# A change to a kernel

A Trainium2 kernel in Tile. Each change is traced through the code before it is run; then its result is given, and at the end why.

## The inputs

From the reference program:

~~~python
D_MODEL = 1024
BATCH = 1
SEQ = 2048
DEPTH = 1
PLE_DIM = 256
MIX_WIDTH = D_MODEL
GDN_WIDTH = MIX_WIDTH // 2
HGRN_WIDTH = MIX_WIDTH - GDN_WIDTH
HEAD_DIM = 128
GDN_HEADS = GDN_WIDTH // HEAD_DIM
HGRN_HEADS = HGRN_WIDTH // HEAD_DIM
CONV_WIDTH = 4
GDN_CHUNK = 64
HGRN_CHUNK = 16
D_FF = 4 * D_MODEL
EPS = 1e-6
OFF_GDN_QKV = 0
OFF_GDN_Z = OFF_GDN_QKV + 3 * GDN_WIDTH
OFF_GDN_A = OFF_GDN_Z + GDN_WIDTH
OFF_GDN_B = OFF_GDN_A + GDN_HEADS
OFF_HG_F = OFF_GDN_B + GDN_HEADS
OFF_HG_I = OFF_HG_F + HGRN_WIDTH
OFF_HG_Q = OFF_HG_I + HGRN_WIDTH
OFF_HG_G = OFF_HG_Q + HGRN_WIDTH
IN_COLS = OFF_HG_G + HGRN_WIDTH
kernel_name = 'hymba_gdn_hgrn2_sandwich_ple'
_drawn_inputs = setup_inputs
def setup_inputs(seed: int = 0) -> dict:
    key = jax.random.key(seed)
    ks = jax.random.split(key, 20)
    f32 = jnp.float32
    nrm = lambda k, shape, scale: scale * jax.random.normal(k, shape, f32)
    gain = lambda k, shape: 1.0 + 0.02 * jax.random.normal(k, shape, f32)
    return {
        'x': jax.random.normal(ks[0], (BATCH, SEQ, D_MODEL), f32),
        'p': jax.random.normal(ks[1], (DEPTH, BATCH, SEQ, PLE_DIM), f32),
        'pre_mix_norm': gain(ks[2], (DEPTH, D_MODEL)),
        'w_in': nrm(ks[3], (DEPTH, D_MODEL, IN_COLS), D_MODEL ** -0.5),
        'gdn_conv': nrm(ks[4], (DEPTH, CONV_WIDTH, 3 * GDN_WIDTH), CONV_WIDTH ** -0.5),
        'gdn_a_log': jnp.log(jax.random.uniform(ks[5], (DEPTH, GDN_HEADS), f32, 1.0, 16.0)),
        'gdn_dt_bias': nrm(ks[6], (DEPTH, GDN_HEADS), 0.1),
        'gdn_norm': gain(ks[7], (DEPTH, HEAD_DIM)),
        'hgrn_lb_logits': nrm(ks[8], (DEPTH, HGRN_WIDTH), 1.0),
        'hgrn_norm': gain(ks[9], (DEPTH, HEAD_DIM)),
        'w_out': nrm(ks[10], (DEPTH, MIX_WIDTH, D_MODEL), MIX_WIDTH ** -0.5),
        'post_mix_norm': gain(ks[11], (DEPTH, D_MODEL)),
        'pre_mlp_norm': gain(ks[12], (DEPTH, D_MODEL)),
        'w_mlp_up': nrm(ks[13], (DEPTH, D_MODEL, D_FF), D_MODEL ** -0.5),
        'w_mlp_down': nrm(ks[14], (DEPTH, D_FF, D_MODEL), D_FF ** -0.5),
        'post_mlp_norm': gain(ks[15], (DEPTH, D_MODEL)),
        'w_ple_proj': nrm(ks[16], (DEPTH, PLE_DIM, D_MODEL), PLE_DIM ** -0.5),
        'ple_norm': gain(ks[17], (DEPTH, D_MODEL)),
        'w_ple_gate': nrm(ks[18], (DEPTH, D_MODEL, D_MODEL), D_MODEL ** -0.5),
    }
def setup_inputs(seed=0):
    import zlib
    import numpy as np
    out = dict(_drawn_inputs(seed))
    spreads = {}
    factors = {'gdn_a_log': 4.188,
     'gdn_dt_bias': 8.0,
     'gdn_norm': 21.2,
     'hgrn_norm': 15.867,
     'post_mix_norm': 10.544,
     'pre_mlp_norm': 14.339,
     'post_mlp_norm': 18.501,
     'ple_norm': 36.394}
    for name, (base, spread) in spreads.items():
        noise = np.random.default_rng([zlib.crc32(name.encode()), seed]).standard_normal(out[name].shape)
        drawn = base * np.exp(spread * noise) if base else spread * noise
        out[name] = __import__('jax').numpy.asarray(drawn.astype(out[name].dtype))
    for name, factor in factors.items():
        out[name] = (out[name] * factor).astype(out[name].dtype)
    return out
~~~

## The kernel

This version passes the check below. Parts that the changes do not touch are left out, as marked.

~~~python
from contextlib import ExitStack
from functools import partial
import numpy as np
import concourse.bass as bass
import concourse.tile as tile
from concourse import mybir
from concourse._compat import with_exitstack
F32 = mybir.dt.float32
F32R = mybir.dt.float32r
BF16 = mybir.dt.bfloat16
U32 = mybir.dt.uint32
AF = mybir.ActivationFunctionType
ALU = mybir.AluOpType
AX = mybir.AxisListType
PSUM = bass.MemoryType.PSUM
DRAM = bass.MemoryType.DRAM
P = 128
T = 2048
D = 1024
KD = D // P
QT = 512
NQ = T // QT
NC = QT // P
FF = 4096
PLE = 256
EPS = 1e-6
LEVELS = (1, 2, 4, 8, 16, 32, 64)
SB = 32
NB = P // SB
GR = P // (NC * NB)
GC = SB // GR
R_PREMIX, R_POSTMIX, R_PREMLP, R_POSTMLP, R_PLE = 0, 8, 16, 24, 32
R_GNORM, R_HNORM, R_LB, R_CONV = 40, 41, 42, 46
N_ROWS = R_CONV + 48
C_IDENT, C_NEG, C_UNIT, C_MASK = 0, 1, 2, 3
N_CONST = C_MASK + 2 * len(LEVELS)
OUT_STEPS = (1, 5) + tuple(range(7, 15)) + (15, 25)
MLP_STEPS = (1, 5) + tuple(range(7, 15))
A_STEPS = ((4, 6, 7, 9, 10, 12, 14, 16, 17, 18, 19, 20, 21, 22, 24, 26, 28, 30, 32, 34, 36)
           + tuple(range(38, 50)) + (50, 52, 54, 55, 57, 59))
I_STEPS = (22,)
B_STEPS = (24, 26, 28, 30, 32, 34, 36, 38, 40, 42, 43, 44, 45, 46, 48, 50, 51, 53, 55)
A_LAST = A_STEPS[:14] + (24, 25, 27, 28, 29, 30, 31) + tuple(range(32, 44)) + (44, 46, 48, 49, 51, 53)
B_LAST = (24, 25, 26, 27, 28, 29, 30, 31, 32, 33, 34, 35, 36, 37, 39, 41, 42, 44, 46)
LAST = 44
def constants():
    j = np.arange(P)[:, None]
    i = np.arange(P)[None, :]
    c = np.zeros((P, N_CONST, P), np.float32)
    c[:, C_IDENT] = (i == j)
    c[:, C_NEG] = np.where(j <= i, 0.0, -1e30)
    c[:, C_UNIT] = (i % SB == GC * (j % GR) + i // SB)
    for n, s in enumerate(LEVELS):
# ... lines 54 to 58 left out
def trunk(ctx, tc, x, xT, pT, vecs, w_in, w_ab, gdn_a_log, gdn_dt_bias, w_out, w_up, w_down,
          w_ple, w_gate, consts, out):
    nc = tc.nc
    V, S, G, PE = nc.vector, nc.scalar, nc.gpsimd, nc.tensor
    cp = ctx.enter_context(tc.tile_pool(name="cp", bufs=1))
    ra = ctx.enter_context(tc.tile_pool(name="ra", bufs=10))
    wctx = ctx.enter_context(ExitStack())
    wp = wctx.enter_context(tc.tile_pool(name="wp", bufs=3, side="right"))
    st = ctx.enter_context(tc.tile_pool(name="st", bufs=2))
    sm = ctx.enter_context(tc.tile_pool(name="sm", bufs=3))
    dr = ctx.enter_context(tc.tile_pool(name="dr", bufs=1, space=DRAM))
    pm = ctx.enter_context(tc.tile_pool(name="pm", bufs=2, space=PSUM))
    pp = ctx.enter_context(tc.tile_pool(name="pp", bufs=4, space=PSUM))
    ph = pp
    po = ctx.enter_context(tc.tile_pool(name="po", bufs=2, space=PSUM))
    def bank(name, pool=None):
        return (pool or pm).tile([P, QT], F32, tag="ps", name=name)
    def blk(c):
        return slice(c * P, (c + 1) * P)
    mixers = ctx.enter_context(ExitStack())
    cm = mixers.enter_context(tc.tile_pool(name="cm", bufs=1))
    cst = cm.tile([P, N_CONST, P], F32, name="cst")
    rows = cp.tile([N_ROWS, P], F32, name="rows")
# ... lines 82 to 91 left out
    def col(r):
        return cols[:, r : r + 1]
# ... lines 94 to 100 left out
    def vectors():
        ps = bank("ps_rows", pp)
        PE.transpose(ps[:, :N_ROWS], rows, ident[:N_ROWS, :N_ROWS])
# ... lines 104 to 106 left out
        V.tensor_tensor(lb, lg, lg, ALU.subtract)
# ... lines 108 to 110 left out
        V.tensor_tensor(lb, lb, lb, ALU.subtract)
# ... lines 112 to 121 left out
    V.tensor_copy(ones, one)
    def rsqrt(v):
        G.tensor_tensor(v, v, mhalf, ALU.pow)
    def split(t, eng, raw):
        S.activation(t[:, 0], raw, AF.Copy)
        eng.tensor_tensor(t[:, 1], raw, t[:, 0], ALU.subtract)
    def weights(name, src, k=KD):
        w = wp.tile([P, 2, k, P], F32R, tag="whl", name=f"w_{name}")
        raw = wp.tile([P, k, P], F32, tag="raw", name=f"raw_{name}", bufs=2)
# ... lines 131 to 137 stand in the diff
        cached[key] = c
    def reload(key, name):
        w = wp.tile([P, 2, KD, P], F32R, tag="whl", name=f"w_{name}")
        nc.sync.dma_start(w.bitcast(F32).rearrange("p h k n -> p (h k n)"), cached[key])
        return w
    def gemm(ps, terms):
        n = len(terms)
        for i, (a, b) in enumerate(terms):
            PE.matmul(ps, a, b, start=i == 0, stop=i == n - 1)
    def project(ps, w, xt):
        terms = []
        for k, xk in enumerate(xt):
            terms += [(w[:, 0, k, :], xk[:, 0, :]), (w[:, 0, k, :], xk[:, 1, :]), (w[:, 1, k, :], xk[:, 0, :])]
        gemm(ps, terms)
    def operand(pool, src, name, scale=None, rsb=None, raw=None, stage=None):
        if raw is None:
            raw = stage.tile([P, QT], F32, tag="ld", name=f"raw_{name}", bufs=2)
            nc.sync.dma_start(raw, src)
        if scale is not None:
            V.scalar_tensor_tensor(raw, raw, scale, rsb, ALU.mult, ALU.mult)
        t = pool.tile([P, 2, QT], F32R, tag="ring", name=name)
        split(t, V, raw)
# ... lines 160 to 162 left out
    def split_in_place(t):
        S.activation(t[:, 0], plain(t), AF.Copy)
        V.tensor_tensor(t[:, 1], plain(t), t[:, 0], ALU.subtract)
    def squares(acc, src, k, name, eng=V):
        if acc is None:
            acc = st.tile([P, QT], F32, tag="acc", name=f"acc_{name}", bufs=3)
            S.activation(acc, src, AF.Square)
        else:
            sq = st.tile([P, QT], F32, tag="sq", name=f"sq_{name}_{k}", bufs=1)
            S.activation(sq, src, AF.Square)
            eng.tensor_tensor(acc, acc, sq, ALU.add)
        return acc
    def spread(m, name):
        rd = dr.tile([1, QT], F32, name=f"rd_{name}")
        nc.sync.dma_start(rd.rearrange("o (p n) -> (o p) n", n=NC), m)
        return rd
    def spread_load(rd, name, pool=None, tag="rsb", bufs=2):
        rsb = (pool or st).tile([P, QT], F32, tag=tag, name=f"rsb_{name}", bufs=bufs)
        nc.sync.dma_start(rsb, rd.broadcast_to([P, QT]))
        return rsb
    def row_norm(acc, scale, eps, name):
        out = []
        for _ in norm_steps(acc, scale, eps, name, out.append):
            pass
        return out[0]
    def tok(q):
        return slice(q * QT, (q + 1) * QT)
    mixd = [[dr.tile([P, QT], F32, name=f"mixd{q}_{k}") for k in range(KD)] for q in range(NQ)]
    h1d = [[dr.tile([P, QT], F32, name=f"h1d{q}_{k}") for k in range(KD)] for q in range(NQ)]
    h2d = [[dr.tile([P, QT], F32, name=f"h2d{q}_{k}") for k in range(KD)] for q in range(NQ)]
    ed = [[dr.tile([P, QT], F32, name=f"ed{q}_{k}") for k in range(KD)] for q in range(NQ)]
    ple_r = [None] * NQ
    def norm_steps(acc, scale, eps, name, done, pool=None):
        hl = st.tile([P, 2, QT], F32R, tag="hl", name=f"hl_{name}", bufs=1)
        split(hl, V, acc)
# ... lines 198 to 201 left out
        row = acc[0:1, :]
        S.activation(row, ps[0:1, :], AF.Copy)
        sd = dr.tile([1, QT], F32, name=f"sd_{name}")
        nc.sync.dma_start(sd, row)
# ... lines 206 to 211 left out
        rd = dr.tile([1, QT], F32, name=f"rd_{name}")
        nc.sync.dma_start(rd.rearrange("o (p n) -> (o p) n", n=NC), m)
        done(rd)
    def stage_ple(i, name):
        raw = wp.tile([P, KD, P], F32, tag="raw", name=f"raw_{name}", bufs=2)
        nc.sync.dma_start(raw.rearrange("p (d k) n -> p d k n", k=2),
                          w_ple[4 * i : 4 * i + 4].rearrange("d p k n -> p d k n"))
        def ready(eng):
            w = wp.tile([P, 2, KD, P], F32R, tag="whl", name=f"w_{name}")
            for half in range(2):
                sl = slice(half * KD // 2, (half + 1) * KD // 2)
                split(w[:, :, sl], eng, raw[:, sl])
            return w
        return ready
    def embed_tile(q, d, w, pt, accs, pool, bufs):
# ... lines 227 to 230 left out
        accs[q] = squares(accs[q], ps, d, f"e{q}")
        return lambda: nc.sync.dma_start(ed[q][d], e)
    ctx.enter_context(tc.manual_schedule(engines={mybir.EngineType.PE}))
# ... lines 234 to 239 left out
    def mix_operands(q):
        xin[q] = []
        for k in range(KD):
# ... lines 243 to 245 left out
            xin[q].append(t)
            yield
    clock, agenda = [0], {}
    def tick():
        for gen in agenda.pop(clock[0], ()):
            next(gen, None)
        clock[0] += 1
    with ExitStack() as ectx:
        es = ectx.enter_context(tc.tile_pool(name="es", bufs=1))
        with tc.manual_schedule(engines={mybir.EngineType.SP}):
            ple0 = stage_ple(0, "plea0")
            praw = [es.tile([P, 2, QT], F32, name=f"praw{q}") for q in range(2)]
            nc.sync.dma_start(praw[0], pT[:, tok(0)].rearrange("(k p) t -> p k t", p=P))
            rows4 = x[tok(0), :].rearrange("(p c) d -> p c d", c=NC)
            xs = es.tile([P, NC, D], F32, name="xs")
# ... lines 261 to 263 left out
            nc.sync.dma_start(rows, vecs)
            nc.sync.dma_start(dec[:, 0:1], gdn_a_log.rearrange("o h -> h o"))
            nc.sync.dma_start(dec[:, 1:2], gdn_dt_bias.rearrange("o h -> h o"))
            nc.sync.dma_start(praw[1], pT[:, tok(1)].rearrange("(k p) t -> p k t", p=P))
            ple1 = stage_ple(1, "plea1")
            xraw = es.tile([P, KD, QT], F32, name="xraw")
            for k in range(0, KD, 2):
                nc.sync.dma_start(xraw[:, k : k + 2],
                                  xT[k * P : (k + 2) * P, tok(0)].rearrange("(k p) t -> p k t", p=P))
            nc.sync.dma_start(cst[:, C_NEG:], consts[:, C_NEG:])
            ple = [ple0(V), None]
            pts = [[operand(ra, None, f"pT{q}_{k}", raw=praw[q][:, k]) for k in range(2)] for q in range(1)]
# ... lines 276 to 278 left out
            V.tensor_scalar(ss, ss, 1.0 / D, EPS, ALU.mult, ALU.add)
            rsqrt(ss)
            stores = []
            for d in range(4):
                stores.append(embed_tile(0, d, ple[0], pts[0], accs, es, 6))
                if d == 1:
                    vectors()
            pts.append([operand(ra, None, f"pT1_{k}", raw=praw[1][:, k]) for k in range(2)])
            ple[1] = ple1(V)
            x_r[0] = spread(ss, "x0")
            rsb = spread_load(x_r[0], "x0")
            for d, q in [(d, 1) for d in range(4)] + [(d, q) for d in range(4, KD) for q in range(2)]:
                stores.append(embed_tile(q, d, ple[d // 4], pts[q], accs, es, 6))
                stores.pop(0)()
                if len(xts[0]) < KD:
                    k = len(xts[0])
                    xts[0].append(operand(ra, None, f"xt0_{k}", col(R_PREMIX + k), rsb, raw=xraw[:, k]))
            for f in stores:
                f()
    with mixers as mctx:
        mp = mctx.enter_context(tc.tile_pool(name="mp", bufs=1))
        m2 = mctx.enter_context(tc.tile_pool(name="m2", bufs=2))
        def flat(t):
            return t.rearrange("p a b -> p (a b)")
        def mt(name, tag, bufs=1, shape=(P, NC, P)):
            return mp.tile(list(shape), F32, tag=tag, name=name, bufs=bufs)
# ... lines 305 to 311 left out
        for h in range(8):
            s0 = mp.tile([P, P], F32, tag=f"S{h}", name=f"S{h}_0", bufs=2)
            V.memset(s0, 0.0)
            state[h] = s0
        def x_scale(q):
            ss2 = sm.tile([P, 2, NC], F32, tag="ss2", name=f"ss2_x{q}")
            rows4 = x[tok(q), :].rearrange("(p c) d -> p c d", c=NC)
# ... lines 319 to 326 left out
            V.tensor_scalar(ss, ss, 1.0 / D, EPS, ALU.mult, ALU.add)
# ... lines 328 to 330 left out
        def stage(name, src, k=KD):
            raw = wp.tile([P, k, P], F32, tag="raw", name=f"raw_{name}", bufs=2)
            nc.sync.dma_start(raw, src)
            def ready():
                w = wp.tile([P, 2, k, P], F32R, tag="whl", name=f"w_{name}")
                split(w, G, raw)
                return w
            return ready
        def decays(ps, q):
# ... lines 340 to 351 left out
            for c in range(NC):
                V.tensor_tensor_scan(gb[0:4, blk(c)], one[0:4, :], sp[:, blk(c)], 0.0, ALU.mult, ALU.add)
            gd = dr.tile([4, QT], F32, name=f"gd{q}")
# ... lines 355 to 358 left out
            for c in range(NC):
                PE.transpose(ps[:, c * 36 : (c + 1) * 36], gb[:, blk(c)], ident[:36, :36])
# ... lines 361 to 363 left out
        def silu2(dst, src, name):
            th = m2.tile([P, QT], F32, tag="th", name=f"th_{name}")
            S.activation(th, src, AF.Tanh, scale=0.5)
            V.scalar_tensor_tensor(dst, th, 1.0, src, ALU.add, ALU.mult)
# ... lines 368 to 374 left out
        def conv_silu(ps, j, name, tag, bufs):
            acc = m2.tile([P, QT], F32, tag="tmp", name=f"acc_{name}")
            S.activation(acc, ps, AF.Copy, scale=col(R_CONV + 36 + j))
            for tap in range(3):
                w, d = col(R_CONV + tap * 12 + j), 3 - tap
                V.scalar_tensor_tensor(acc[:, d:], ps[:, : QT - d], w, acc[:, d:], ALU.mult, ALU.add)
            V.tensor_tensor(acc[:, :3], acc[:, :3], bound[:, j, :], ALU.add)
# ... lines 382 to 385 left out
        def turned(src, name, pool=None):
# ... lines 387 to 397 left out
        def finish(q, h, pso, zt, extra, eps, n):
            og = st.tile([P, QT], F32, tag="late", name=f"og_{n}")
            sq = st.tile([P, QT], F32, tag="acc", name=f"osq_{n}", bufs=3)
# ... lines 401 to 404 left out
            rd = []
            yield from norm_steps(sq, 1.0, eps, n, rd.append)
            yield
            rsb = spread_load(rd[0], n)
# ... lines 409 to 411 left out
        def gdn_mixer(q, h, live):
# ... lines 413 to 426 left out
            for c in range(NC):
                V.scalar_tensor_tensor(e[:, c, :], gf[:, c, :], gc[:, c : c + 1], negm, ALU.subtract, ALU.add)
# ... lines 429 to 431 left out
            kT = live.pop("k")
# ... lines 433 to 439 left out
            for c in range(NC):
                junk = m2.tile([P, P], BF16, tag="jk", name=f"jk_{n}_{c}")
                S.activation(junk, psk[:, blk(c)], AF.Square, accum_out=ssk[:, c : c + 1])
                S.activation(ktail[:, c, :], psk[:, blk(c)], AF.Copy, scale=tail[:, c : c + 1])
            V.tensor_scalar(ssk, ssk, 4 * EPS, None, ALU.add)
# ... lines 445 to 452 left out
            qT = live.pop("q")
            q2 = m2.tile([P, QT], F32, tag="q2", name=f"q2_{n}")
            S.activation(q2, qT, AF.Square, scale=(EPS * P) ** 0.5)
            u = mt(f"u_{n}", "u")
            qk = mt(f"qk_{n}", "qk", 2)
            for c in range(0, NC, 2):
                ps = bank(f"kk_{n}_{c}", pp).rearrange("p (a b i) -> p a b i", a=2, b=2)
                for a in range(2):
                    sl = blk(c + a)
# ... lines 462 to 471 left out
            psv = turned(live.pop("v"), f"v{n}", pp)
            vt = mt(f"vt_{n}", "vt", 2)
            S.activation(flat(vt), psv, AF.Copy)
            ud = dr.tile([NC, NB, SB, SB], F32, name=f"ud_{n}")
# ... lines 476 to 491 left out
            xd = dr.tile([NC, NB, SB, SB], F32, name=f"xd_{n}")
# ... lines 493 to 495 left out
            G.memset(xx[:, :, P:], 0.0)
# ... lines 497 to 502 left out
            for lev in (5, 6):
# ... lines 504 to 508 left out
                for c in range(NC):
                    PE.matmul(psp[:, blk(c)], um[lev][:, c, :], xx[:, c, :P], start=True, stop=True)
# ... lines 511 to 523 left out
                else:
                    psd = bank(f"psd_{n}_{lev}", pp)
                    for c in range(NC):
                        PE.matmul(psd[:, blk(c)], pt[:, c, :], xx[:, c, P:], start=True, stop=True)
                    V.tensor_tensor(xx[:, :, P:], xx[:, :, P:], psd.rearrange("p (c n) -> p c n", n=P), ALU.add)
            yield
            pso = bank(f"pso_{n}", po)
            for c in range(NC):
                s = state[h]
                psa = bank(f"psa_{n}_{c}", pp)[:, :P]
                PE.matmul(psa, kg[:, blk(c)], s, start=True, stop=True)
                r = m2.tile([P, P], F32, tag="r", name=f"r_{n}_{c}", bufs=1)
                V.scalar_tensor_tensor(r, vt[:, c, :], inv[:, c : c + 1], psa, ALU.mult, ALU.subtract)
# ... lines 537 to 546 left out
                PE.matmul(pso[:, blk(c)], s, qg[:, blk(c)], start=True, stop=False)
                PE.matmul(pso[:, blk(c)], w, qk[:, c, :], start=False, stop=True)
                state[h] = s2
                yield
            yield from finish(q, h, pso, live.pop("z"), q2, 4 * EPS * EPS * P, n)
        def hgrn_mixer(q, h, live):
            n = f"h{q}_{h}"
            f, k, qq, v, zt = (live.pop(x) for x in "fkqvz")
            att = mt(f"att_{n}", "att")
            ps = bank(f"at_{n}_d", ph)
            for c in range(NC):
                PE.matmul(ps[:, blk(c)], k[:, blk(c)], qq[:, blk(c)], start=True, stop=True)
# ... lines 559 to 562 left out
            for lev, s in enumerate(LEVELS):
# ... lines 564 to 568 left out
                for c in range(NC):
                    odd = qv[:, c * nb // NC : (c + 1) * nb // NC, 1, :]
                    PE.matmul(ps[:, c * P // 2 : (c + 1) * P // 2], k[:, blk(c)], odd, start=True, stop=True)
# ... lines 572 to 585 left out
            pso = bank(f"pso_{n}", po)
            for c in range(NC):
# ... lines 588 to 592 left out
                PE.matmul(pso[:, blk(c)], s, qq[:, blk(c)], start=True, stop=False)
                PE.matmul(pso[:, blk(c)], v[:, c, :], att[:, c, :], start=False, stop=True)
                state[4 + h] = s2
                yield
            yield from finish(q, 4 + h, pso, zt, None, 4 * EPS, n)
# ... lines 598 to 618 left out
        def turn_i(q, h, b):
            n = f"h{q}_{h}"
            v = m2.tile([P, NC, P], F32, tag="v", name=f"v_{n}", bufs=2)
            S.activation(flat(v), turned(b.pop("i"), f"i{n}", ph), AF.Copy)
# ... lines 623 to 633 left out
        def at(t, gen, offsets):
            for o in offsets:
                agenda.setdefault(t + o, []).append(gen)
        def call(t, fn):
# ... lines 638 to 640 left out
            at(t, once(), (0,))
        STEPS = SPT = 3
        for q in range(NQ):
            works.append((f"ab{q}", "ab", w_ab, q, None, None, None, None))
            for h in range(4):
                g, b = {}, {}
                t = SPT * len(works)
                for j, then in KINDS:
                    works.append((f"{j}_{q}_{h}", f"in{j + h}", w_in[j + h], q, h, then, g, b))
                a_steps, b_steps = (A_LAST, B_LAST) if (q, h) == (NQ - 1, 3) else (A_STEPS, B_STEPS)
                at(t, gdn_mixer(q, h, g), a_steps)
                at(t, turn_i(q, h, b), I_STEPS)
                at(t, hgrn_mixer(q, h, b), b_steps)
# ... lines 654 to 658 left out
        def split_work(j):
            if j < len(works):
                split_w[j] = staged.pop(j)() if j in staged else reload(works[j][1], works[j][0])
        def keep_work(j):
            if works[j][3] == 0:
                keep(works[j][1], split_w[j])
        def load_x(q):
            rsb = spread_load(x_r[q], f"x{q}", m2, "rsx", 1)
            xts[q] = []
# ... lines 668 to 674 stand in the diff
            call(per_q * q, boundary)
        for q in range(2):
            at(0, norm_steps(accs[q], 1.0 / D, EPS, f"e{q}", partial(ple_r.__setitem__, q)),
               [4 * q + i for i in (0, 2, 4, 5)])
        with tc.manual_schedule(engines={mybir.EngineType.SP}):
            stage_work(0)
            stage_work(1)
            split_work(0)
            stage_work(2)
            split_work(1)
            for j, (name, key, src, q, h, then, g, b) in enumerate(works):
# ... lines 686 to 689 left out
                w, xt = split_w.pop(j), xts[q]
                terms = []
                for k, xk in enumerate(xt):
                    terms += [(w[:, 0, k, :], xk[:, 0, :]), (w[:, 0, k, :], xk[:, 1, :]), (w[:, 1, k, :], xk[:, 0, :])]
                nt = len(terms)
                for s in range(SPT):
                    for i in range(s * nt // SPT, (s + 1) * nt // SPT):
                        PE.matmul(ps, *terms[i], start=i == 0, stop=i == nt - 1)
                    if s == SPT - 1:
                        if h is None:
                            at(clock[0], decays(ps, q), (0, 2, 3))
# ... lines 701 to 705 left out
            pts = {q: [operand(ra, pT[blk(k), tok(q)], f"pT{q}_{k}", stage=m2) for k in range(2)] for q in qs}
            ple = [w(G) for w in ple]
            fill = [(q, d) for d in range(KD) for q in qs]
            accs, store = {q: None for q in qs}, None
            at(clock[0], mix_operands(0), range(5, 21, 2))
            while clock[0] <= last:
                if fill:
                    q, d = fill.pop(0)
                    new = embed_tile(q, d, ple[d // 4], pts[q], accs, m2, 2)
                    if store:
                        store()
                    store = new
                    if d == KD - 1:
                        at(clock[0], norm_steps(accs[q], 1.0 / D, EPS, f"e{q}", partial(ple_r.__setitem__, q)),
                           [1 + 3 * (q - 2) + i for i in (0, 2, 4, 5)])
                elif store:
                    store()
                    store = None
                tick()
    second.append(ctx.enter_context(tc.tile_pool(name="rb", bufs=18, reuse_waits="tile")))
    f2 = ctx.enter_context(tc.tile_pool(name="f2", bufs=1, reuse_waits="tile"))
    octx = ctx.enter_context(ExitStack())
    tp = octx.enter_context(tc.tile_pool(name="tp", bufs=2, reuse_waits="tile"))
    beat = [0]
    def later(gen, offsets):
        for o in offsets:
            agenda.setdefault(clock[0] + o, []).append(gen)
# ... lines 733 to 737 left out
    def product(ps, w, xt, start=True, stop=True):
        terms = []
        for wk, xk in zip(w, xt):
            terms += [(wk[0], xk[:, 0, :]), (wk[0], xk[:, 1, :]), (wk[1], xk[:, 0, :])]
        n = len(terms)
        for i, (a, b) in enumerate(terms):
# ... lines 744 to 746 left out
    def ytile(name):
        return f2.tile([P, QT], F32, tag="y", name=name, bufs=16)
    def late(src, name):
        t = st.tile([P, QT], F32, tag="late", name=name)
        nc.sync.dma_start(t, src)
        return t
    h1_r = [None] * NQ
    def rstd_steps(acc, scale, eps, name, done, pool=None, home=None):
        hl = st.tile([P, 2, QT], F32R, tag="hl", name=f"hl_{name}", bufs=1)
        split(hl, V, acc)
        yield
        ps = bank(f"nrm_{name}", pool or pp)
        PE.matmul(ps, ones, hl[:, 0, :], start=True, stop=False)
        PE.matmul(ps, ones, hl[:, 1, :], start=False, stop=True)
        r = home() if home else st.tile([P, QT], F32, tag="rsb", name=f"r_{name}", bufs=2)
        t = st.tile([P, QT], F32, tag="sq", name=f"rr_{name}", bufs=1)
        V.tensor_scalar(acc, ps, scale, eps, ALU.mult, ALU.add)
        S.activation(r, acc, AF.Ln)
        S.activation(r, r, AF.Exp, scale=-0.5)
        S.activation(t, r, AF.Square)
        V.tensor_tensor(t, t, acc, ALU.mult)
# ... lines 768 to 800 stand in the diff
    tops = {}
    hnd = {}
    def moving(half, n, k, raw):
        x = next_pool().tile([P, 2, QT], F32R, tag="ring", name=f"t{n}_{half}_{k}")
        split(x, V, raw)
        tops[half][n].append(x)
    def start_operands(half):
        tops[half] = {n: [] for n in ("11", "3", "1", "2", "21", "4", "22")}
    def early_operands():
        start_operands(0)
        for kk in range(KD):
            b = tp.tile([P, QT], F32, tag="stg", name=f"be_{kk}")
            nc.sync.dma_start(b, h1d[0][kk])
            V.scalar_tensor_tensor(b, b, col(R_PREMLP + kk), h1_r[0], ALU.mult, ALU.mult)
            hnd[kk] = dr.tile([P, QT], F32, name=f"hn_{kk}")
# ... lines 816 to 818 left out
    def up_operands(half, rsb, place):
# ... lines 820 to 823 left out
        for k in range(KD // 2):
            n = f"{half}_{k}"
            b11, b21, b12, b22, t3, t2, t4 = place(n)
            for b, s, kk in ((b12(), 1, k), (b22(), 1, k + KD // 2), (b11(), 0, k), (b21(), 0, k + KD // 2)):
# ... lines 828 to 830 left out
                nc.sync.dma_start(b, h1d[qs[s]][kk])
                V.scalar_tensor_tensor(b, b, col(R_PREMLP + kk), rsb[s], ALU.mult, ALU.mult)
# ... lines 833 to 835 left out
            V.tensor_tensor(t3(), b22(), b12(), ALU.subtract)
            V.tensor_tensor(b12(), b12(), b11(), ALU.subtract)
# ... lines 838 to 841 left out
            V.tensor_tensor(t2(), b22(), b12(), ALU.subtract)
# ... lines 843 to 846 left out
            V.tensor_tensor(t4(), b21(), t2(), ALU.subtract)
# ... lines 848 to 850 left out
    def once(make):
        kept = []
        def get():
            if not kept:
                kept.append(make())
            return kept[0]
        return get
    def place_out(n):
        r = [wp.tile([P, KD, P], F32, tag="raw", name=f"b{i}_{n}", bufs=2).rearrange("p (a c) n -> p a (c n)", a=2)
# ... lines 860 to 862 left out
    def place_down(n):
        return [once(lambda i=i: ytile(f"b{i}_{n}")) for i in range(7)]
    order = [(q, d) for q in range(NQ) for d in range(KD)]
    staged, ready = {}, {}
    def stage_out(j):
        if j < len(order) and order[j][0] < RAW:
            raw = wp.tile([P, KD, P], F32, tag="raw", name=f"raw_out{j}", bufs=2)
            nc.sync.dma_start(raw, w_out[order[j][1]])
            staged[j] = raw
    def ready_out(j):
        if j >= len(order):
            return
        if j not in staged:
            ready[j] = reload(f"out{order[j][1]}", f"out{j}")
            return
        ready[j] = wp.tile([P, 2, KD, P], F32R, tag="whl", name=f"w_out{j}")
# ... lines 879 to 885 stand in the diff
    stage_out(2)
    ready_out(1)
    prep = None
    for j, (q, d) in enumerate(order):
        if d == 0:
            ys, acc = [], None
            if q + 1 < NQ:
                later(mix_operands(q + 1), range(2, 18, 2))
        ready_out(j + 2)
        stage_out(j + 3)
        if (q, d) == (2, 6):
            early = early_operands()
            later(early, range(KD))
        if prep is None and h1_r[1] is not None:
            run(early)
            prep = up_operands(0, h1_r, place_out)
            later(prep, range(0, 24, 1))
        ps = bank(f"mmo_{q}_{d}", pp)
        product(ps, columns(ready.pop(j)), xin[q])
        y = ytile(f"yo{q}_{d}")
# ... lines 906 to 917 stand in the diff
    NG = FF // P // 2
    def up_weights(half, g, x):
        n = f"{half}_{g}"
# ... lines 921 to 927 stand in the diff
        def to(k, raw):
            x[k] = block(f"wu{k}_{n}")
            split(x[k].rearrange("p h k n -> p h (k n)"), V, raw)
        to("11", a["11"])
# ... lines 932 to 939 stand in the diff
        V.tensor_tensor(s2, s1, a["11"], ALU.subtract)
        yield
        to("2", s2)
        yield
        to("3", a["21"])
        yield
        to("22", a["22"])
        s4 = ytile(f"s4_{n}")
        V.tensor_tensor(s4, a["12"], s2, ALU.subtract)
        yield
# ... lines 950 to 980 stand in the diff
        V.tensor_tensor(t1, c["12"], c["11"], ALU.subtract)
# ... lines 982 to 989 stand in the diff
        c = {}
        def add(new, old, ps):
            if old != new:
                c[new] = ytile(f"u{new}_{n}")
            V.tensor_tensor(c[new], c[old], ps, ALU.add)
        pools = (pp, pp, pm, po, pp, pp, pm, po)
        seven = (("11", "11"), ("12", "21"), ("2", "2"), ("3", "3"), ("22", "4"), ("1", "1"), ("4", "22"))
        if together:
            sums = [bank(f"u{w}_{n}", pool) for (w, m), pool in zip(seven, pools)]
            for k in range(KD // 2):
                for ps, (w, m) in zip(sums, seven):
                    product(ps, columns(x[w])[k : k + 1], t[m][k : k + 1], k == 0, k == KD // 2 - 1)
# ... lines 1002 to 1007 stand in the diff
                ps = bank(f"u{w}_{n}", pools[i])
                product(ps, columns(x[w]), t[m])
            if i == 0:
                c["u"] = ytile(f"u_{n}")
                S.activation(c["u"], ps, AF.Copy)
            elif i == 1:
                add("11", "u", ps)
            elif i == 2:
                add("u", "u", ps)
            elif i == 3:
                add("22", "u", ps)
            elif i == 4:
                add("21", "22", ps)
            elif i == 5:
                add("22", "22", ps)
                add("u", "u", ps)
            else:
                add("u", "u", ps)
                c["12"] = c["u"]
# ... lines 1027 to 1033 stand in the diff
        DOWN = (("11", "11"), ("12", "21"), ("21", "11"), ("22", "21"), ("11", "12"), ("12", "22"), ("21", "12"),
                ("22", "22"))
    ND = len(DOWN) * NG
    LOOK = 3
    ring = {}
    def down_pair(half, j):
        if j >= ND:
            return
        wn, hn = DOWN[j // NG]
        g = j % NG
        a = bp.tile([P, 2, QT], F32R, tag="blk", name=f"da_{half}_{j}")
        if len(wn) == 2:
            raw = ytile(f"dr_{half}_{j}")
# ... lines 1047 to 1053 stand in the diff
        split_in_place(b)
        ring[half, j] = a, b
    def down_pairs(half):
        for j in range(LOOK):
            down_pair(half, j)
            yield
    def down(half, between):
        qs = (2 * half, 2 * half + 1)
        acc = [None, None]
        y = {}
        def close(s, tiles):
            for d, t in enumerate(tiles):
                acc[s] = squares(acc[s], t, f"{len(y)}_{d}", f"y{qs[s]}", G)
        def end(s, pool):
            ys = y["11"] + y["21"] if s == 0 else y["12"] + y["22"]
            later(normed(qs[s], ys, acc[s], lambda d, q=qs[s]: h1d[q][d], R_POSTMLP, h2d[qs[s]], "y", pool=pool),
                  MLP_STEPS)
        def copies(ps, n):
            y[n] = [ytile(f"y{n}_{half}_{d}") for d in range(4)]
            for t, b in zip(y[n], ps):
                S.activation(t, b, AF.Copy)
        def sums(ps, n, m):
            new = y[m] if n == m else [ytile(f"y{n}_{half}_{d}") for d in range(4)]
            for t, u, b in zip(new, y[m], ps):
                V.tensor_tensor(t, u, b, ALU.add)
            y[n] = new
        for i, (wn, hn) in enumerate(DOWN):
            first = STRASSEN_DOWN or i % 2 == 0
            final = STRASSEN_DOWN or i % 2 == 1
            if first:
                odd = (i if STRASSEN_DOWN else i // 2) % 2
# ... lines 1085 to 1090 stand in the diff
                a, b = ring.pop((half, j))
                for d in range(4):
                    mm(ps[d], a[:, 0, blk(d)], b[:, 0, :], first and g == 0, False)
                    mm(ps[d], a[:, 0, blk(d)], b[:, 1, :], False, False)
                    mm(ps[d], a[:, 1, blk(d)], b[:, 0, :], False, final and g == NG - 1)
            if STRASSEN_DOWN:
                if i == 0:
                    copies(ps, "u")
                elif i == 1:
                    sums(ps, "11", "u")
                    close(0, y["11"])
                elif i == 2:
                    sums(ps, "u", "u")
                elif i == 3:
                    sums(ps, "22", "u")
                elif i == 4:
                    sums(ps, "21", "22")
                    close(0, y["21"])
                    end(0, pp)
                elif i == 5:
                    sums(ps, "22", "22")
                    sums(ps, "u", "u")
                    close(1, y["22"])
                else:
                    sums(ps, "u", "u")
                    y["12"] = y["u"]
                    close(1, y["12"])
                    end(1, None)
            elif final:
                n = wn[0] + hn[1]
                copies(ps, n)
                close(int(hn[1]) - 1, y[n])
                if wn[0] == "2":
                    end(int(hn[1]) - 1, (po, None)[int(hn[1]) - 1])
    def gate_operands(q):
        xin[q] = []
        for k in range(KD):
# ... lines 1128 to 1130 left out
            xin[q].append(t)
            yield
    gated = {}
    def gate_weights(half, d):
# ... lines 1135 to 1139 left out
        for k in range(2):
            raw = ytile(f"rg_{half}_{d}_{k}")
            nc.sync.dma_start(raw.rearrange("p (k n) -> p k n", n=P), w_gate[d][:, k * KD // 2 : (k + 1) * KD // 2])
            t = block(f"wg_{half}_{d}_{k}")
            split(t.rearrange("p h k n -> p h (k n)"), V, raw)
            gated[half, d].append(t)
# ... lines 1146 to 1149 left out
    x = {}
    run(up_weights(0, 0, x))
    for half in range(2):
        for g in range(NG):
            between = {}
            if g + 1 < NG:
                nxt = {}
                gen = up_weights(half, g + 1, nxt)
# ... lines 1158 to 1169 stand in the diff
            x, nxt = {}, {}
# ... lines 1171 to 1177 stand in the diff
            between = {i: [gen] for i in (3, 1)}
            ops = [gate_operands(0), gate_operands(1)]
            for n, o in enumerate(ops):
                for i in range(56 - 8 * n, 56 - 8 * n - 9, -1):
                    between.setdefault(i, []).append(o)
        down(half, between)
# ... lines 1184 to 1189 stand in the diff
        if half == 0:
            later(gate_operands(2), range(8, 24, 2))
            later(gate_operands(3), range(26, 42, 2))
        for d in range(KD):
            w = gated.pop((half, d))
            gate_weights(half, d + 2)
            for s, q in enumerate(qs):
                n = f"{q}_{d}"
                e = ytile(f"eg{n}")
                nc.sync.dma_start(e, ed[q][d])
                V.scalar_tensor_tensor(e, e, ple_w[:, d : d + 1], rsb[s], ALU.mult, ALU.mult)
                ps = bank(f"mmg_{n}", pp)
                product(ps, columns(*w), xin[q])
                th = ytile(f"tg{n}")
# ... lines 1204 to 1207 left out
                nc.sync.dma_start(out[blk(d), tok(q)], th)
    while agenda:
        tick()
    assert not agenda
# ... lines 1212 to 1214 left out
def kernel(x, p, pre_mix_norm, w_in, gdn_conv, gdn_a_log, gdn_dt_bias, gdn_norm, hgrn_lb_logits,
# ... lines 1216 to 1218 left out
    from concourse.bass_utils import run_bass_kernel_spmd as _run
# ... lines 1220 to 1224 left out
    ab = np.zeros((D, P), w.dtype)
    ab[:, 0:4], ab[:, 32:36] = w[:, 2048:2052], w[:, 2052:2056]
    given = [
        ("x", a(x)[0]), ("xT", a(x)[0].T), ("pT", a(p)[0, 0].T), ("vecs", vecs),
# ... lines 1229 to 1231 left out
        ("w_up", tiles(a(w_mlp_up)[0])), ("w_down", a(w_mlp_down)[0]), ("w_ple", tiles(a(w_ple_proj)[0])),
# ... lines 1233 to 1236 left out
    for name, v in given:
        v = np.ascontiguousarray(v)
        arrays[f"in_{name}_dram"] = v
        args.append(nc.dram_tensor(f"in_{name}_dram", v.shape, mybir.dt.from_np(v.dtype),
                                   kind="ExternalInput").ap())
    args.append(nc.dram_tensor("out_0_dram", (D, T), F32, kind="ExternalOutput").ap())
# ... lines 1243 to 1246 left out
~~~

## The check

Each version is built for the chip and then run in the instruction-level simulator with its race detector on. The run must end, and the outputs must be finite and agree with the reference within bounds. A version can fail by a data race, a semaphore race, a deadlock, NaN or inf, wrong values, a read of memory that it has not written, or a refusal by the build. The simulator fills memory that was never written with NaN and refuses most reads of bytes that still belong to an earlier tile. Tile gives a tile its slot at its first write; tiles of one tag take their slots in the order in which the code first writes them, while other ready work may be reordered; a deadlock over slots is found when the kernel is built. The race detector takes semaphore waits and drains, with what follows from them, as order. Queue order serves between TensorE's matmuls and transposes, except in the row-tile case below; on another engine it does not order a compute instruction's write after an earlier compute instruction's read, whatever the distance. It also counts as data races, when nothing orders them, two engines on one PSUM bank and 32-partition quadrant, reads included; two matmuls from different row tiles of one tiling mode into one bank and quadrant; and two Pool instructions in which different Q7 cores both read or both write the same 16 partitions, the cores being counted from each operand's start partition. A wait on an engine's compute instruction covers its earlier compute instructions. Most reads of SBUF or PSUM bytes last written under another tensor's name are refused, padding included.

## Change 1, to the kernel above

~~~diff
--- before.py
+++ after.py
@@ -131,7 +131,7 @@
         nc.sync.dma_start(raw, src)
         split(w, G, raw)
         return w
-    cached = {}
+    cached, sumd = {}, {}
     def keep(key, w):
         c = dr.tile([P, 2 * KD * P], F32, name=f"cache_{key}")
         nc.sync.dma_start(c, w.bitcast(F32).rearrange("p h k n -> p (h k n)"))
@@ -668,7 +668,26 @@
             for k in range(KD):
                 xts[q].append(operand(ra, xT[blk(k), tok(q)], f"xt{q}_{k}", col(R_PREMIX + k), rsb, stage=m2))
                 yield
+        def down_sums(g):
+            a = [wp.tile([P, 2, QT], F32, tag="raw", name=f"wd{g}_{i}", bufs=2) for i in range(2)]
+            for i in range(2):
+                nc.sync.dma_start(a[i].rearrange("p c n -> p (c n)"), w_down[blk(g + i * FF // P // 2), :])
+            yield
+            (a11, a21), (a12, a22) = ((t[:, 0], t[:, 1]) for t in a)
+            V.tensor_tensor(a22, a22, a21, ALU.add)
+            V.tensor_tensor(a21, a11, a21, ALU.subtract)
+            yield
+            V.tensor_tensor(a11, a22, a11, ALU.subtract)
+            V.tensor_tensor(a12, a12, a11, ALU.subtract)
+            yield
+            for i, names in enumerate((("2", "3"), ("4", "1"))):
+                c = dr.tile([P, 2 * QT], F32, name=f"sumd{g}_{i}")
+                nc.sync.dma_start(c, a[i].rearrange("p c n -> p (c n)"))
+                for k, n in enumerate(names):
+                    sumd[n, g] = c, k
         per_q = SPT * (1 + 8 * 4)
+        for g in range(FF // P // 2):
+            at(per_q + 6 + 18 * g, down_sums(g), (0, 4, 6, 10))
         for q in range(1, NQ):
             at(per_q * (q - 1) + 30, x_scale(q), range(0, 20, 2))
             at(per_q * q, load_x(q), (-6, -4) + (-1,) * 6)
@@ -768,33 +787,49 @@
         V.tensor_scalar(t, t, -0.5, 1.5, ALU.mult, ALU.add)
         V.tensor_tensor(r, r, t, ALU.mult)
         done(r)
+    def row_of(rows, q):
+        def store(r):
+            rows[q] = dr.tile([1, QT], F32, name=f"row{len(kept_rows)}")
+            kept_rows.append(rows[q])
+            nc.sync.dma_start(rows[q], r[0:1, :])
+        return store
+    kept_rows = []
+    def residual(q, y_of, rsb, skip, gain, dst, name, sums=None):
+        xk = late(skip(0), f"x{name}{q}_0")
+        y = y_of(0)
+        total, put = None, None
+        for d in range(KD):
+            yield
+            if put:
+                nc.sync.dma_start(*put)
+            if d + 1 < KD:
+                nxt, ynxt = late(skip(d + 1), f"x{name}{q}_{d + 1}"), y_of(d + 1)
+            V.scalar_tensor_tensor(y, y, col(gain + d), rsb, ALU.mult, ALU.mult)
+            V.tensor_tensor(y, y, xk, ALU.add)
+            put = dst[d], y
+            if sums is not None:
+                total = squares(total, y, d, f"{sums}{q}")
+            xk, y = nxt, ynxt
+        yield
+        nc.sync.dma_start(*put)
+        return total
     def normed(q, ys, acc, skip, gain, dst, name, sums=None, pool=None):
         rd = []
         yield from rstd_steps(acc, 1.0 / D, EPS, f"{name}{q}", rd.append, pool)
-        rsb = rd[0]
-        xk = late(skip(0), f"x{name}{q}_0")
-        total = None
-        for d in range(KD):
-            yield
-            nxt = late(skip(d + 1), f"x{name}{q}_{d + 1}") if d + 1 < KD else None
-            y = ys[d]
-            V.scalar_tensor_tensor(y, y, col(gain + d), rsb, ALU.mult, ALU.mult)
-            V.tensor_tensor(y, y, xk, ALU.add)
-            nc.sync.dma_start(dst[d], y)
-            if sums is not None:
-                total = squares(total, y, d, f"{sums}{q}")
-            xk = nxt
-        if sums is None:
-            return
-        yield
-        if q < 2:
+        total = yield from residual(q, lambda d: ys[d], rd[0], skip, gain, dst, name, sums)
+        if sums is not None:
             yield from rstd_steps(total, 1.0 / D, EPS, f"{sums}{q}", partial(h1_r.__setitem__, q), pool,
                                   lambda: tp.tile([P, QT], F32, tag="rsn", name=f"rn{q}"))
-            return
-        def store(r):
-            h1_r[q] = dr.tile([1, QT], F32, name=f"rn_{q}")
-            nc.sync.dma_start(h1_r[q], r[0:1, :])
-        yield from rstd_steps(total, 1.0 / D, EPS, f"{sums}{q}", store, pool)
+    o_r = {}
+    def passed(q):
+        rsb = spread_load(o_r[q], f"po{q}")
+        def y_of(d):
+            y = ytile(f"yp{q}_{d}")
+            nc.sync.dma_start(y, yod[q][d])
+            return y
+        total = yield from residual(q, y_of, rsb, lambda d: xT[blk(d), tok(q)], R_POSTMIX, h1d[q], "p", "h")
+        yield from rstd_steps(total, 1.0 / D, EPS, f"h{q}", row_of(h1_r, q), po)
+    yod = {q: [dr.tile([P, QT], F32, name=f"yod{q}_{d}") for d in range(KD)] for q in (2, 3)}
     def run(gen):
         for _ in gen:
             pass
@@ -879,7 +914,7 @@
         split(ready[j], G if order[j][0] == 0 else V, staged.pop(j))
         if order[j][0] == 0:
             keep(f"out{order[j][1]}", ready[j])
-    RAW = 3
+    RAW = 1
     stage_out(0)
     stage_out(1)
     ready_out(0)
@@ -906,12 +941,16 @@
         S.activation(y, ps, AF.Copy)
         acc = squares(acc, ps, d, f"o{q}")
         ys.append(y)
-        if d == KD - 1:
-            later(normed(q, ys, acc, lambda d, q=q: xT[blk(d), tok(q)], R_POSTMIX, h1d[q], "o", "h",
-                         po if q == NQ - 1 else None), OUT_STEPS)
+        if q >= 2:
+            nc.sync.dma_start(yod[q][d], y)
+        if d == KD - 1 and q < 2:
+            later(normed(q, ys, acc, lambda d, q=q: xT[blk(d), tok(q)], R_POSTMIX, h1d[q], "o", "h"), OUT_STEPS)
+        elif d == KD - 1:
+            later(rstd_steps(acc, 1.0 / D, EPS, f"o{q}", row_of(o_r, q), po), OUT_STEPS[:2])
     run(prep)
     octx.close()
     wctx.close()
+    ctx.enter_context(tc.manual_schedule(engines={mybir.EngineType.SP}))
     bp = ctx.enter_context(tc.tile_pool(name="bp", bufs=10, side="right", reuse_waits="tile"))
     def block(name):
         return bp.tile([P, 2, KD // 2, P], F32R, tag="blk", name=name)
@@ -921,7 +960,7 @@
         kh = KD // 2
         a1, a2 = w_up[g], w_up[g + NG]
         a = {}
-        for k, src in (("11", a1[:, :kh]), ("21", a2[:, :kh]), ("22", a2[:, kh:])):
+        for k, src in (("11", a1[:, :kh]), ("21", a2[:, :kh]), ("22", a2[:, kh:]), ("12", a1[:, kh:])):
             a[k] = ytile(f"a{k}_{n}")
             nc.sync.dma_start(a[k].rearrange("p (k n) -> p k n", n=P), src)
         yield
@@ -932,8 +971,6 @@
         s1 = ytile(f"s1_{n}")
         V.tensor_tensor(s1, a["21"], a["22"], ALU.add)
         V.tensor_tensor(a["21"], a["11"], a["21"], ALU.subtract)
-        a["12"] = ytile(f"a12_{n}")
-        nc.sync.dma_start(a["12"].rearrange("p (k n) -> p k n", n=P), a1[:, kh:])
         yield
         to("12", a["12"])
         s2 = ytile(f"s2_{n}")
@@ -950,31 +987,17 @@
         to("1", s1)
         to("4", s4)
     STRASSEN_DOWN = True
-    hidd, sumd = {}, {}
+    hidd = {}
     def keep_hidden(half, g, n, t):
         hidd[half, n, g] = dr.tile([P, QT], F32, name=f"hid{n}_{half}_{g}")
         nc.sync.dma_start(hidd[half, n, g], t)
     def down_quadrant(i, j, g):
         return w_down[blk(g + NG * j), i * D // 2 : (i + 1) * D // 2]
-    def down_sums(g):
-        a = {}
-        for n, i, j in (("22", 1, 1), ("21", 1, 0), ("11", 0, 0), ("12", 0, 1)):
-            a[n] = st.tile([P, QT], F32, tag="late" if i else "rsb", name=f"wd{n}_{g}", bufs=2)
-            nc.sync.dma_start(a[n], down_quadrant(i, j, g))
-        yield
-        G.tensor_tensor(a["22"], a["22"], a["21"], ALU.add)
-        G.tensor_tensor(a["21"], a["11"], a["21"], ALU.subtract)
-        yield
-        G.tensor_tensor(a["11"], a["22"], a["11"], ALU.subtract)
-        G.tensor_tensor(a["12"], a["12"], a["11"], ALU.subtract)
-        for n, s in (("1", "22"), ("3", "21"), ("2", "11"), ("4", "12")):
-            sumd[n, g] = dr.tile([P, QT], F32, name=f"sumd{n}_{g}")
-            nc.sync.dma_start(sumd[n, g], a[s])
     def hidden(half, g, c):
         n = f"{half}_{g}"
-        for k in ("11", "22", "21"):
-            keep_hidden(half, g, k, c[k])
+        keep_hidden(half, g, "22", c["22"])
         if not STRASSEN_DOWN:
+            yield
             keep_hidden(half, g, "12", c["12"])
             return
         t1, t2, t4 = (ytile(f"ht{k}_{n}") for k in (1, 2, 4))
@@ -982,8 +1005,10 @@
         V.tensor_tensor(c["12"], c["22"], c["12"], ALU.subtract)
         V.tensor_tensor(t2, c["22"], t1, ALU.subtract)
         V.tensor_tensor(t4, c["21"], t2, ALU.subtract)
+        yield
         for k, t in (("1", t1), ("3", c["12"]), ("2", t2), ("4", t4)):
             keep_hidden(half, g, k, t)
+    stored = []
     def up(half, g, x, between, together=False):
         n = f"{half}_{g}"
         t = tops[half]
@@ -1002,6 +1027,11 @@
         for i, (w, m) in enumerate(seven):
             for gen in between.get(i, ()):
                 next(gen, None)
+            if i == 2 and stored:
+                next(stored.pop(0), None)
+            if i in (3, 6):
+                k = "11" if i == 3 else "21"
+                keep_hidden(half, g, k, c[k])
             if together:
                 ps = sums[i]
             else:
@@ -1027,7 +1057,9 @@
             for k in {1: ("11",), 4: ("21",), 5: ("22",), 6: ("12",)}.get(i, ()):
                 S.activation(c[k], c[k], AF.Relu)
                 S.activation(c[k], c[k], AF.Square)
-        hidden(half, g, c)
+        gen = hidden(half, g, c)
+        next(gen)
+        stored.append(gen)
     if STRASSEN_DOWN:
         DOWN = (("11", "11"), ("12", "21"), ("2", "2"), ("3", "3"), ("22", "4"), ("1", "1"), ("4", "22"))
     else:
@@ -1047,7 +1079,8 @@
             nc.sync.dma_start(raw, down_quadrant(int(wn[0]) - 1, int(wn[1]) - 1, g))
         else:
             raw = plain(a)
-            nc.sync.dma_start(raw, sumd[wn, g])
+            tile, at = sumd[wn, g]
+            nc.sync.dma_start(raw, tile[:, at * QT : (at + 1) * QT])
         b = bp.tile([P, 2, QT], F32R, tag="blk", name=f"db_{half}_{j}")
         nc.sync.dma_start(plain(b), hidd[half, hn, g])
         split(a, V, raw)
@@ -1085,6 +1118,8 @@
                 ps = [bank(f"d{half}_{i}_{d}", (pm, pm, po, po)[d] if odd else pp) for d in range(4)]
             for g in range(NG):
                 j = i * NG + g
+                if j == 2:
+                    next(stored.pop(0), None)
                 for gen in between.get(ND - j, ()):
                     next(gen, None)
                 down_pair(half, j + LOOK)
@@ -1158,12 +1193,11 @@
                 between = {i: [gen] for i in range(7)}
             else:
                 pairs = down_pairs(half)
-                between = {i: [pairs] for i in (0, 2, 4)}
-            if half == 0 and STRASSEN_DOWN and g >= 3:
-                first, end = ((g - 3 + e) * NG // (NG - 3) for e in (0, 1))
-                for o, gen in enumerate(map(down_sums, range(first, end))):
-                    for i in (1, 3, 5) if end - first == 1 else ((0, 1, 3), (3, 4, 6))[o]:
-                        between.setdefault(i, []).append(gen)
+                between = {i: [pairs] for i in (2, 4, 6)}
+            if half == 0 and g == 1:
+                later(passed(2), list(range(2, 38, 4)) + [40, 46])
+            if half == 0 and g == 6:
+                later(passed(3), list(range(2, 38, 4)) + [40, 46])
             up(half, g, x, between, half == 0 and g == 0)
             x = nxt
         if half == 0:
@@ -1171,7 +1205,7 @@
             gen = up_weights(1, 0, x)
             between = {i: [gen] for i in range(1, 8)}
             ops = up_operands(1, [spread_load(h1_r[q], f"n{q}") for q in (2, 3)], place_down)
-            for i in range(ND - 3, ND - 25, -1):
+            for i in range(ND - 4, ND - 67, -3):
                 between.setdefault(i, []).append(ops)
         else:
             gen = first_gates()
@@ -1184,6 +1218,7 @@
         for v in between.values():
             for gen in v:
                 run(gen)
+        assert not stored
     for half in range(2):
         qs = (2 * half, 2 * half + 1)
         rsb = [spread_load(ple_r[q], f"pg{q}", None, "acc", 3) for q in qs]
~~~

### Trace

1. Hunks in order.
- `cached, sumd = {}, {}`: a dictionary moves up.
- New `down_sums(g)`: two `raw` tiles of `wp` (bufs 2), V sums, DRAM tiles `sumd{g}_{i}`, agenda entries from `per_q + 6 + 18 * g`.
- `row_of`, `residual`, rewritten `normed`, `passed`, `yod`: DRAM rows, `late`, `y` and `acc` tiles, and a store deferred by one step.
- `RAW = 1`: out weights of q >= 1 are reloaded.
- Output loop: q >= 2 stores y to `yod` and only runs `rstd_steps` with `OUT_STEPS[:2]`.
- SP becomes manually ordered for the rest.
- `up_weights`: the "12" load moves to the front.
- `hidden` becomes a generator, with `stored` holding it; the "11" and "21" stores move inside `up`.
- `down_pair` reads half of a `sumd` tile; `down` pops `stored` at j == 2.
- `between` offsets change; `passed(2)` and `passed(3)` are queued at g 1 and 6; `assert not stored` is added.

2. `down_sums` values. `a[0]` takes row block g, 1024 columns in `[P, 2, QT]`, so `a11` is columns 0-511 and `a21` is 512-1023. `a[1]` takes block g + 16, giving `a12` and `a22`. In the old code "21" was (i=1, j=0), which is the second column half of block g: the same. The sums have the same signs. The old map was 1 from "22", 3 from "21", 2 from "11", 4 from "12". The new pairs are `("2", "3")` for `a[0]` = (a11, a21) and `("4", "1")` for `a[1]` = (a12, a22). They agree. `down_pair` reads columns `at * QT` on, with `at` 0 or 1: in bounds.

3. `down_sums` timing. `per_q` = 3 * 33 = 99. g = 0 runs at 105, 109, 111, 115; g = 7 at 231 to 241; g = 15 at 375 to 385. The works end near step 396, so all four calls run. Calls are 18 apart and 10 long, so two `raw` slots do not overlap between g values. Both shapes are 4096 bytes per partition. Could weight staging for q = 0 still hold `raw`? `keep_work` caches q == 0 keys, and step 105 is work 35, past the 33 works of q = 0; the staging condition itself is in left-out lines. The names `tile` and `at` inside `down_pair` are locals, and `bp.tile` is an attribute, so shadowing does no harm.

4. `RAW = 1`. For q = 0, `ready_out` splits and calls `keep(f"out{d}")`. For j = 8, `reload("out0", ...)` is called at j = 6, after `keep` for j = 0 ran at the start. For j = 15, key `out7` was kept when `ready_out(7)` ran at j = 5. Every key exists before its reload.

5. `normed` for q < 2 with `OUT_STEPS`, which has 2 + 8 + 2 = 12 entries. `rstd_steps` has one yield, after `split(hl, V, acc)`.
- Call 1 (offset 1) stops there.
- Call 2 (offset 5) finishes it, enters `residual`, loads `xk` and stops at the yield of d = 0.
- Call 3 (offset 7) does d = 0 and stops at d = 1.
- Call 4 issues `put` for d = 0 and does d = 1.
- Call 10 (offset 14) does d = 7, leaves the loop and stops at the yield after it.
- Call 11 (offset 15) issues the last `put`, returns `total`, and the second `rstd_steps` splits.
- Call 12 (offset 25) ends it and sets `h1_r[q]`.

Twelve calls for twelve entries.

6. `passed` with `list(range(2, 38, 4)) + [40, 46]`: 9 + 2 = 11 entries. Call 1 issues `spread_load` and the first loads and stops at d = 0; call 9 does d = 7 and stops; call 10 issues the last `put` and the split; call 11 runs the matmuls and `row_of`. Eleven needed, eleven given. `o_r[q]` is set by the second of `OUT_STEPS[:2]`, whose `rstd_steps` needs exactly two calls.

7. `normed` from `end` in `down`, with `sums` None. The call is `later(normed(qs[s], ys, acc[s], ..., R_POSTMLP, h2d[qs[s]], "y", pool=pool), MLP_STEPS)`. `MLP_STEPS = (1, 5) + tuple(range(7, 15))` has 2 + 8 = 10 entries, and no hunk touches it. By the count of step 5, call 10 (offset 14) does d = 7, sets `put = dst[7], y` and stops at the `yield` after the loop. The store `nc.sync.dma_start(*put)` behind that yield needs call 11. Is there one? `later` adds one agenda entry per offset, and `tick` does `next(gen, None)` once per entry. The closing `while agenda: tick()` only drains entries that exist. The generator is passed nowhere else and not to `run`. The old loop issued `nc.sync.dma_start(dst[d], y)` in the body of d, then returned at `if sums is None: return`, so its tenth call stored d = 7. Now the eleventh never comes.

8. What is lost. `end(0, pp)` and `end(1, None)` run for both halves, so `h2d[q][7]` is never written for any q in 0 to 3. Nothing else printed names `h2d` as a destination. The DRAM tile has its own name `h2d{q}_7`. Its readers: `gate_operands(q)` runs `for k in range(KD)` to build `xin[q]`, which the gate matmuls consume; its loading line is left out. The post-MLP stream reaches the output only through `h2d`, since `y` goes to `dst` and nowhere else, so k = 7 is needed either as a gate operand or as the residual at the end. The read is of a tile with no writer, so no slot or contents were ever given to it.

9. `hidden` and `stored`. `up` runs `next(gen)` to the yield, then appends. The next `up` at i == 2 pops it and stores "1", "3", "2", "4". At i == 3, `c["11"]` was made at i = 1 and activated; at i == 6, `c["21"]` was made at i = 4. After g = 15 the last generator is popped in `down` at j == 2. The first `up` of half 1 finds the list empty, and `assert not stored` holds. For j = 0 to 5 the pairs read `hidd["11"]` of small g, all stored. `DOWN` part 2 reads "2" from j = 32, well after j = 2.

10. Manual SP order. `up_operands(1, ...)` is made before `down(0)` and loads `h1_r[2]` and `h1_r[3]`; `passed(3)` starts at g = 6 and needs 46 ticks out of the roughly ten remaining `up` calls of 84 matmuls. The tick rate is in left-out lines, but the earlier 12-step and 42-offset agendas suggest about eight matmuls per tick, which leaves room. A slot cycle between SP and V in the `y` tag cannot be formed in full from the printed lines, so it stays only possible.

11. Weighing. The sums, the reloads, the new agenda counts for q < 2 and `passed`, and the deferred hidden stores all close. The one certain fault on every schedule is the MLP `normed`: `residual` needs one more step than `MLP_STEPS` gives, so the last store of each token block is never emitted and `h2d[q][7]` is read unwritten. A deadlock from the fixed SP order ranks below as unproven. NaN would be the later symptom if the read itself were let through. The forecast is a read of memory that was never written.

Verdict before the run: it reads memory that it has not written, or goes out of bounds (chance of passing: 3 in 100).

### Result

The version produced NaN or inf.

~~~text
NonfiniteError: h2d0_7_173 has 65536 nan elements, 100%
~~~

## Trying a fix

Steps 7 and 8 found this fault. `h2d0_7_173` is `h2d[0][7]`, and its 65536 NaN elements are all of [128, 512]: its store needs call 11, while `MLP_STEPS` gives ten. Skipping the last yield when `sums` is None supplies it within call 10, for all q.

~~~diff
--- before.py
+++ after.py
@@ -811,5 +811,6 @@
                 total = squares(total, y, d, f"{sums}{q}")
             xk, y = nxt, ynxt
-        yield
+        if sums is not None:
+            yield
         nc.sync.dma_start(*put)
         return total
~~~

Call 10 now computes d = 7, issues its store and ends, so every `h2d[q][7]` is written before the gate operands read it. `OUT_STEPS` and `passed` pass `sums` and keep their twelve and eleven calls. The store directly follows its add, so no later load into a `y` slot stands before it in the SP order. What remains is a slot cycle through the added reader of that `y` tile, or a second fault that the NaN hid. Chance of passing: 87 in 100.

The patched version passed the check.

The pass confirms that the missing last store was the fault, and the patch cures it; the patched version was not run on a chip. For this caller it gives up the one-step deferral of the last store, while the other seven stores keep theirs. An eleventh offset in `MLP_STEPS`, 15, is another place to mend and would keep that deferral. The run shows no slot cycle.

## Why change 1 failed

The rule that decides the case: by the code, each `next` in `tick` runs a generator to its next `yield`, so whatever stands behind a `yield` needs one more entry in the list of offsets, the last `yield` included. Before the change the loop stored inside the body of d, so ten offsets were enough.

The code settles the chip's case: no instruction fills that DRAM tile, so the gate stage would use whatever lies there and the output would be harmed (not run).

The trace in hindsight. Step 7 decided it. The named cause is the real one, though the check reported NaN rather than a refused read, which step 11 allowed for as a later symptom.

Step 8 misleads where it argues from the missing writer to a missing slot: the message names `h2d0_7` as memory with 65536 elements. That no contents were given to it is true; its NaN is the fill of memory that was never written.

The counts of calls in steps 3, 5, 6 and 9 hold on recount. Step 8's reader, step 3's staging condition and step 10's tick rate rested on left-out lines, the last a guess. Step 10 left a slot deadlock possible. The failing version was built and run, and the patched version, which keeps the manual SP order, passed, so the build found no such deadlock in either.

To carry over. When a generator stepped by a fixed list of offsets gains a `yield` with any work behind it, recount the resumptions against the list at every call site, including lists the change does not touch.
